# A change to a kernel

A Trainium2 kernel in raw Bass. Each change is traced through the code before it is run; then its result is given, and at the end why.

## The inputs

From the reference program:

~~~python
D_MODEL = 1024
BATCH = 1
SEQ = 1024
DEPTH = 1
PLE_DIM = 256
RWKV_WIDTH = 512
RWKV_HEAD = 64
RWKV_HEADS = RWKV_WIDTH // RWKV_HEAD
DECAY_LORA = 64
AAA_LORA = 64
GATE_LORA = 128
GMLP_WIDTH = D_MODEL - RWKV_WIDTH
GMLP_HEADS = 8
GMLP_HEAD = GMLP_WIDTH // GMLP_HEADS
CHUNK = 128
D_FF = 2816
RMS_EPS = 1e-6
LN_EPS = 1e-5
GN_EPS = 64e-5
RWKV_COLS = 3 * RWKV_WIDTH + DECAY_LORA + AAA_LORA + GATE_LORA
IN_COLS = RWKV_COLS + 2 * GMLP_WIDTH
RWKV_SPLITS = (RWKV_WIDTH, 2 * RWKV_WIDTH, 3 * RWKV_WIDTH,
               3 * RWKV_WIDTH + DECAY_LORA, 3 * RWKV_WIDTH + DECAY_LORA + AAA_LORA)
kernel_name = 'hybrid_rwkv7_chunked_gmlp_macaron_ple'
~~~

The reference program's inputs, by name, type and shape:

~~~text
x: float32 [1, 1024, 1024]
p: float32 [1, 1, 1024, 256]
norm_ffn1: float32 [1, 1024]
ffn1_w1: float32 [1, 1024, 2816]
ffn1_w3: float32 [1, 1024, 2816]
ffn1_w2: float32 [1, 2816, 1024]
norm_mix: float32 [1, 1024]
w_in: float32 [1, 1024, 2816]
shift_mu: float32 [1, 1792]
rwkv_w0: float32 [1, 512]
rwkv_w_decay: float32 [1, 64, 512]
rwkv_a0: float32 [1, 512]
rwkv_w_aaa: float32 [1, 64, 512]
rwkv_w_gate: float32 [1, 128, 512]
rwkv_k_k: float32 [1, 512]
rwkv_k_a: float32 [1, 512]
rwkv_r_k: float32 [1, 8, 64]
rwkv_gn_g: float32 [1, 512]
rwkv_gn_b: float32 [1, 512]
sgu_ln_g: float32 [1, 512]
sgu_ln_b: float32 [1, 512]
sgu_w_s: float32 [1, 8, 128, 128]
sgu_b_s: float32 [1, 8, 128]
w_out: float32 [1, 1024, 1024]
norm_ffn2: float32 [1, 1024]
ffn2_w1: float32 [1, 1024, 2816]
ffn2_w3: float32 [1, 1024, 2816]
ffn2_w2: float32 [1, 2816, 1024]
norm_ple: float32 [1, 1024]
w_ple_gate: float32 [1, 1024, 1024]
w_ple: float32 [1, 256, 1024]
norm_final: float32 [1024]
~~~

## The kernel

This version passes the check below. Parts that the changes do not touch are left out, as marked.

~~~python
from contextlib import ExitStack
import numpy as np
import concourse.bass as bass
from concourse import mybir
F32 = mybir.dt.float32
F32R = mybir.dt.float32r
U32 = mybir.dt.uint32
ALU = mybir.AluOpType
ACT = mybir.ActivationFunctionType
AX_X = mybir.AxisListType.X
P = 128
NB = 512
RAW_SLOTS = 3
SPLIT_SLOTS = 6
UNIT = 1024
# ... lines 16 to 30 left out
def build(nc, io, out):
# ... lines 32 to 34 left out
    KD = D // P
# ... lines 36 to 52 left out
    G = RWKV_HEADS = io["rwkv_r_k"].shape[1]
    HD = io["rwkv_r_k"].shape[2]
    RW = RWKV_HEADS * HD
    KR = RW // P
    C = P
    CHUNKS = T // C
    SHIFTED = io["shift_mu"].shape[1] // P
    ZT = IN_COLS // P
    LORA, GATE = SHIFTED - 2, SHIFTED - 1
    LEVELS = 6
    assert HD == 64 and RW == NB and io["sgu_w_s"].shape[1] == 8 and CHUNKS % 2 == 0
    with ExitStack() as ctx:
# ... lines 65 to 81 left out
        ident = sb("ident", [P, P])
# ... lines 83 to 96 left out
        psum = ctx.enter_context(nc.psum_tensor("psum", [P, 8, NB], F32))
# ... lines 98 to 113 left out
        gain_rows = nc.alloc_sbuf_tensor_at("gain_rows", [P, D], F32, offset=p_at - 2 * NB * 4)
# ... lines 115 to 117 left out
        assert HALVES * NB == T
        KB = 1024
        spaces = [[hid_at, nc.sbuf_usable_end],
                  [wH_at + 2 * UNIT * 4, wH_at + 6 * UNIT * 4],
                  [wL_at + 2 * UNIT * 4, wL_at + 6 * UNIT * 4],
                  [sq_at, sq_at + 8 * NB * 4],
# ... lines 124 to 127 left out
        def over(name, shape, dt=F32, space=None):
            size = int(np.prod(shape[1:])) * (1 if dt == mybir.dt.uint8 else 4)
            size = (size + 31) // 32 * 32
            for n in (range(len(spaces)) if space is None else space):
                if used[n] + size <= spaces[n][1]:
                    at = used[n]
                    used[n] += size
                    placed[name] = at
                    return nc.alloc_sbuf_tensor_at(name, shape, dt, offset=at)
            raise AssertionError(f"no room for {name}: {[(b - u) for (a, b), u in zip(spaces, used)]}")
        def within(name, shape, other, offset):
            return nc.alloc_sbuf_tensor_at(name, shape, F32, offset=placed[other] + offset)
# ... lines 140 to 145 stand in the diff
            w_gate = over("w_gate", [P, RW], F32, CONST)
            w0_rows = over("w0_rows", [P, RW], F32, CONST)
            gn_g = over("gn_g", [P, RW], F32, CONST)
            gn_b = over("gn_b", [P, RW], F32, CONST)
            ln_g = over("ln_g", [P, NB], F32, CONST)
            ln_b = over("ln_b", [P, NB], F32, CONST)
# ... lines 152 to 158 left out
            zc = over("zc", [P, SHIFTED, C + 1], F32, WORK)
            gc = over("gc", [P, 2 * KR, C], F32, WORK)
            zs = over("zs", [P, SHIFTED, C], F32, WORK)
            tanh_w = over("tanh_w", [P, C], F32, WORK)
            sig_g = over("sig_g", [P, C], F32, WORK)
            sig_w = over("sig_w", [P, RW], F32, WORK)
# ... lines 165 to 173 left out
            kpT = over("kpT", [P, KR, C], F32, WORK)
            rkT = over("rkT", [P, KR, C], F32, WORK)
# ... lines 176 to 182 stand in the diff
            g_nat = [over(f"g_nat{b}", [P, RW], F32, WORK) for b in range(2)]
            bonus = over("bonus", [P, 2, G], F32, WORK)
            kk_rn = over("kk_rn", [P, G], F32, WORK)
            nT = over("nT", [P, G, C], F32, WORK)
            xq = over("xq", [P, G, 2, C], F32, WORK)
# ... lines 188 to 195 stand in the diff
            yc = over("yc", [P, RW], F32, WORK)
            ysq = over("ysq", [P, RW], F32, WORK)
            bv = over("bv", [P, RW], F32, WORK)
            mean = over("mean", [P, G], F32, WORK)
            var = over("var", [P, G], F32, WORK)
# ... lines 201 to 203 left out
            vn = over("vn", [P, NB], F32, WORK)
# ... lines 205 to 210 left out
            merge_masks = (shape_masks[:, 7 * C + 2:7 * C + 2 + LEVELS * P].bitcast(U32)
# ... lines 212 to 244 left out
        def items(last):
            return [(0, 0), (1, 0), (0, 1), (1, 1)] if last else [(0, 0), (0, 1), (1, 0), (1, 1)]
        def frees(m, last):
            return (2 if m == 3 else 0) if last else m % 2
        if True:
# ... lines 250 to 262 left out
            PER = dict(
                z_loaded=16, g_loaded=16, shifted=6, lora_in=2, w_raw=1, a_raw=1, g_raw=1, w_biased=1,
                w_sig=1, a_ready=1, g_ready=1, decays=1, exps=5, kk_raw=2, kk_sums=1, kk_clamped=1,
# ... lines 266 to 274 stand in the diff
            def at(name, c, k=None):
                n = PER[name]
                return (c + 2) * n + (n if k is None else k)
# ... lines 278 to 287 left out
        def _(sp):
# ... lines 289 to 297 left out
            def load_chunk(c):
                sp.wait_ge(ev["shifted"], at("shifted", c - 1))
                sp.dma_start(zc[:], z_scratch[0:SHIFTED * P, bass.ds(c * C, C + 1)]
                             .rearrange("(k p) c -> p k c", p=P)).then_inc(ev["z_loaded"], 16)
                sp.wait_ge(ev["sgu"], at("sgu", c - 1))
                sp.dma_start(gc[:], z_scratch[SHIFTED * P:ZT * P, bass.ds(c * C + 1, C)]
                             .rearrange("(k p) c -> p k c", p=P)).then_inc(ev["g_loaded"], 16)
            for s in stages.values():
# ... lines 306 to 311 left out
                with sp.Fori(0, s.iters) as i:
                    for j in range(s.body):
                        u = i * s.body + (s.first + j)
                        sp.wait_ge(w_split, u + (1 + RAW_SLOTS - s.raw_ring))
                        slot = s.raw_at(j)
                        dst = raw[:, slot:slot + UNIT]
                        src = tile_source(s, i, j)
                        if len(src.shape) == 3:
                            dst = dst.rearrange("p (k c) -> p k c", c=P)
                        ready = raw_ready[s.name][j % s.raw_ring]
                        sp.dma_start(dst, src).then_inc(ready, 16)
# ... lines 323 to 331 left out
        def _(pool):
            pool.sem_inc(w_split, RAW_SLOTS)
            pool.memset(ident[:], 0.0).then_inc(made, 1)
# ... lines 335 to 368 left out
            def shift(c, tiles, k):
                n = tiles.stop - tiles.start
                mu0 = VECTORS["shift_mu"]
                mu = vecs[:, mu0 + tiles.start:mu0 + tiles.stop].unsqueeze(2).to_broadcast([P, n, C])
                pool.tensor_tensor(zs[:, tiles, :], zc[:, tiles, 0:C], zc[:, tiles, 1:C + 1],
                                   ALU.subtract).then_inc(ev["shifted"], 1)
                pool.wait_ge(ev["shifted"], at("shifted", c, k + 1))
                pool.tensor_tensor(zs[:, tiles, :], zs[:, tiles, :], mu, ALU.mult).then_inc(ev["shifted"], 1)
                pool.wait_ge(ev["shifted"], at("shifted", c, k + 2))
                pool.tensor_tensor(zs[:, tiles, :], zs[:, tiles, :], zc[:, tiles, 1:C + 1],
                                   ALU.add).then_inc(ev["shifted"], 1)
# ... lines 380 to 391 stand in the diff
                pool.wait_ge(ev["kk_unit"], at("kk_unit", c - 1))
                pool.wait_ge(ev["b_ready"], at("b_ready", c - 1))
                kz, rz = zs[:, KR:2 * KR, :], zs[:, 0:KR, :]
# ... lines 395 to 400 left out
                pool.tensor_tensor(kk_rn[:], kk_rn[:], neg_half[:].to_broadcast([P, G]),
# ... lines 402 to 416 left out
            def head_wide(x):
                return x.unsqueeze(2).to_broadcast([P, G, HD])
            def heads(x):
                return x.rearrange("p (h d) -> p h d", d=HD)
            def pool_tail(c, par):
                pool.wait_ge(ev["var"], at("var", c))
                pool.tensor_tensor(var[:], var[:], neg_half[:].to_broadcast([P, G]), ALU.pow).then_inc(ev["y_rs"], 1)
                pool.wait_ge(ev["y_rs"], at("y_rs", c))
                pool.tensor_tensor(heads(yc[:]), heads(yc[:]), head_wide(var[:]), ALU.mult).then_inc(ev["y_fin"], 1)
                for k, (op, other) in enumerate(((ALU.mult, gn_g), (ALU.add, gn_b), (ALU.add, bv),
                                                 (ALU.mult, g_nat[par]))):
# ... lines 428 to 433 stand in the diff
                    pool.tensor_tensor(x, x, ident[:].unsqueeze(1).to_broadcast([P, 4, C]),
                                       ALU.add).then_inc(ev["x_init"], 1)
# ... lines 436 to 442 stand in the diff
                                   ALU.mult).then_inc(ev["bv"], 1)
                if not last:
                    pool_front(c + 1)
            for s in stages.values():
                if s.name == "w_out":
                    pool.wait_ge(win["copied"], 4 + 2 * ZT)
                    for j in range(2):
# ... lines 450 to 455 stand in the diff
                        for b in range(2):
                            pool_rest(i * 2 + (1 + b), 1 - b, False, False)
# ... lines 458 to 488 left out
        def _(pe):
# ... lines 490 to 496 left out
            def turn_vecs():
                pe.wait_ge(made, 7)
                pe.wait_ge(const_ready, 16 * len(VECTORS))
                pe.transpose(psum[:, 0, 0:n_rows], vec_rows[:], ident[0:n_rows, 0:n_rows]).then_inc(vecs_turned, 1)
# ... lines 501 to 527 left out
            def ffn_products(name, st):
# ... lines 529 to 531 left out
                def group(i, first):
                    for f in range(2):
                        for h in range(HALVES):
                            for w in range(2):
# ... lines 536 to 538 left out
                                bank = 2 * h + w
# ... lines 540 to 553 left out
                    for h in range(HALVES):
                        pe.wait_ge(s["hid_ready"], i * 4 + (3 + h))
                        for d in range(KD):
                            bank = 4 + (h * KD + d) % 4
# ... lines 558 to 606 left out
            def turn_result():
                pe.wait_ge(norm["rooted"], in_norm("final", "rooted", 1))
                for t in range(TT):
                    if t == TT // 2:
                        result_sums(1)
                    for q in range(2):
                        bank = 4 + (2 * t + q) % 4
# ... lines 614 to 655 left out
            def turn_spatial():
                pe.wait_ge(mix_consts, 16 * MIX_CONSTS)
                for h in range(8):
                    m = pe.transpose(psum[:, 4 + h // 4, (h % 4) * P:(h % 4 + 1) * P], ws_rows[:, h, :], ident[:])
                    if h % 4 == 3:
                        m.then_inc(ws_turned, 1)
            def rows(h):
                return slice(HD * (h % 2), HD * (h % 2) + HD)
            def cols(h):
                return slice(HD * h, HD * h + HD)
            def head_at(slot):
                return 2 * (slot % 4) + slot // 4
            def mm(out, lhsT, rhs, start=True, stop=True):
                return pe.matmul(out, lhsT, rhs, start=start, stop=stop)
            def bank3(b):
                return psum[:, b, :].rearrange("p (k c) -> p k c", c=P)
            def pe_front(piece, c, par):
                if piece == 0:
                    pe.wait_ge(ev["lora_in"], at("lora_in", c, 1))
                    pe.wait_ge(ev["gram_used"], at("gram_used", c - 1, 9))
                    mm(psum[:, 4, :], tanh_w[0:64, :], w_lora[0:64, :]).then_inc(ev["w_raw"], 1)
                    pe.wait_ge(ev["gram_used"], at("gram_used", c - 1))
                    for k in range(KR):
                        m = mm(psum[:, 5, k * P:(k + 1) * P], w_lora[64:128, k * P:(k + 1) * P],
# ... lines 680 to 685 stand in the diff
                    pe.wait_ge(ev["sgu"], at("sgu", c - 1))
                    pe.wait_ge(ev["y_placed"], at("y_placed", c - 2))
                    for k in range(KR):
                        m = pe.transpose(psum[:, 7, k * P:(k + 1) * P], gc[:, KR + k, :], ident[:])
# ... lines 690 to 692 left out
                    for k in range(KR):
                        m = mm(psum[:, 4 + k // 2, (k % 2) * 2 * C:(k % 2 + 1) * 2 * C],
                               sig_w[:, k * P:(k + 1) * P], decay_sums)
                    m.then_inc(ev["decays"], 1)
                if piece == 2:
                    pe.wait_ge(ev["kk_raw"], at("kk_raw", c))
                    pe.wait_ge(ev["g_ready"], at("g_ready", c))
                    for k in range(KR):
                        m = mm(psum[:, 6, 2 * k:2 * k + 2], tmpT[:, k, :], head_cols)
                    m.then_inc(ev["kk_sums"], 1)
                if piece == 3:
                    pe.wait_ge(ev["kk_rn"], at("kk_rn", c))
                    for h in range(G):
                        m = mm(psum[rows(h), 6, (h // 2) * P:(h // 2 + 1) * P],
                               kk_rn[:, h:h + 1].to_broadcast([P, HD]), ident[:])
                    m.then_inc(ev["kk_spread"], 1)
                if piece == 4:
                    pe.wait_ge(ev["v_affine"], at("v_affine", c))
                    for h in range(8):
                        m = mm(psum[rows(h), 7, (h // 2) * P:(h // 2 + 1) * P], vn[:, cols(h)], wsT[:, h, :])
                    m.then_inc(ev["mixed"], 1)
                if piece == 5:
                    pe.wait_ge(ev["rk"], at("rk", c))
                    pe.wait_ge(ev["kk_unit"], at("kk_unit", c))
                    for k in range(KR):
                        m = mm(psum[:, 6, 2 * k:2 * k + 2], rkT[:, k, :], rk_heads[:, k, :])
                    m.then_inc(ev["bonus_raw"], 1)
            def pe_turn_y(c):
                pe.wait_ge(ev["y_fin"], at("y_fin", c))
                for k in range(KR):
                    m = pe.transpose(psum[:, 7, k * P:(k + 1) * P], yc[:, k * P:(k + 1) * P], ident[:])
                m.then_inc(ev["y_turned"], 1)
            def pe_turn_x(c, n):
                g = n % 2
                for h in range(4):
                    m = pe.transpose(psum[:, 2 * g, h * P:(h + 1) * P], xq[:, 4 * g + h, 0, :], ident[:])
# ... lines 729 to 767 stand in the diff
                               pr[rows(h), h // 2, :, :].rearrange("p a c -> p (a c)"))
# ... lines 769 to 782 stand in the diff
                        m.then_inc(ev["y"], 1)
# ... lines 784 to 800 stand in the diff
                        if lev < LEVELS - 1:
# ... lines 802 to 836 stand in the diff
                    pe_front(piece, 0, 0)
                pe_rest(0, 0, True, False)
# ... lines 839 to 854 left out
        def _(act):
            def half(h):
                return slice(h * NB, (h + 1) * NB)
# ... lines 858 to 868 left out
            def place_x(h):
                for t in range(h * (TT // 2), (h + 1) * (TT // 2)):
                    act.wait_ge(x_turned, 2 * t + 2)
                    act.activation(hT[:, 4:8, t * P:(t + 1) * P],
                                   psum[:, 4 + 2 * (t % 2) + 1, :].rearrange("p (k c) -> p k c", c=P),
                                   ACT.Copy).then_inc(x_used_act, 1)
# ... lines 875 to 887 left out
            def hidden(name, st):
                s = ffn[name]
                def group(i, first):
                    for f in range(2):
                        for h in range(HALVES):
# ... lines 893 to 898 left out
                            act.activation(hidH[:, f, half(h)], hid[:, h, :], ACT.Copy).then_inc(s["high"], 1)
# ... lines 900 to 905 left out
            def split_p():
                for t in range(TT):
                    act.wait_ge(pT["turned"], t + 1)
                    act.activation(pTH[:, :, t * P:(t + 1) * P],
                                   psum[:, 6 + t % 2, 0:PLE].rearrange("p (k c) -> p k c", c=P),
                                   ACT.Copy).then_inc(pT["high"], 1)
# ... lines 912 to 925 left out
            def load_mix_consts():
# ... lines 927 to 939 left out
                for dst, src in loads:
                    act.dma_start(dst, src).then_inc(mix_consts, 16)
# ... lines 942 to 952 left out
            def act_front(piece, c, par):
                if piece == 0:
                    act.wait_ge(ev["shifted"], at("shifted", c, 3))
                    act.activation(tanh_w[0:64, :], zs[0:64, LORA, :], ACT.Tanh).then_inc(ev["lora_in"], 1)
                    act.activation(sig_g[:], zs[:, GATE, :], ACT.Sigmoid).then_inc(ev["lora_in"], 1)
                    act.wait_ge(ev["a_raw"], at("a_raw", c))
# ... lines 959 to 962 left out
                        m = act.activation(aT[:, k, :], psum[:, 5, k * P:(k + 1) * P], ACT.Sigmoid,
                                           bias=vecs[:, a0 + k:a0 + k + 1])
                    m.then_inc(ev["a_ready"], 1)
                    act.wait_ge(ev["w_biased"], at("w_biased", c))
                    act.activation(sig_w[:], sig_w[:], ACT.Sigmoid).then_inc(ev["w_sig"], 1)
                    act.wait_ge(ev["g_raw"], at("g_raw", c))
                    act.activation(g_nat[par][:], psum[:, 6, :], ACT.Copy).then_inc(ev["g_ready"], 1)
                    act.wait_ge(ev["g_loaded"], at("g_loaded", c))
                    act.activation(gc[:], gc[:], ACT.Gelu).then_inc(ev["gelu"], 1)
                if piece == 2:
                    act.wait_ge(ev["decays"], at("decays", c))
                    act.wait_ge(ev["pr_ready"], at("pr_ready", c - 1))
                    act.wait_ge(ev["b_ready"], at("b_ready", c - 1))
                    act.wait_ge(ev["k_ready"], at("k_ready", c - 1))
# ... lines 977 to 980 left out
                    act.activation(tiles(e_in[:]), incl, ACT.Exp).then_inc(ev["exps"], 1)
                    act.activation(tiles(e_ex[:]), excl, ACT.Exp).then_inc(ev["exps"], 1)
                    act.activation(tiles(e_neg[:]), incl, ACT.Exp, scale=-1.0).then_inc(ev["exps"], 1)
                    act.activation(e_mid[:, par, :].rearrange("p (b k) -> p b k", k=2),
                                   excl[:, :, :, 0], ACT.Exp, scale=-1.0).then_inc(ev["exps"], 1)
                    act.activation(e_end[:, par, :].rearrange("p (b k) -> p b k", k=2),
                                   incl[:, :, :, C - 1], ACT.Exp).then_inc(ev["exps"], 1)
            def by_parity(x):
                return x.rearrange("p (k e d) -> p e k d", e=2, d=HD)
            def parities(bank):
                return psum[:, bank:bank + 2, 0:NB // 2].rearrange("p e (k d) -> p e k d", d=HD)
            def act_place_y(c):
                act.wait_ge(ev["y_turned"], at("y_turned", c))
                act.activation(y_out[:, 0:KR, bass.ds(c * C, C)],
                               psum[:, 7, :].rearrange("p (k c) -> p k c", c=P),
                               ACT.Copy).then_inc(ev["y_placed"], 1)
            def act_copy_xt(c, n):
                g = n % 2
                act.wait_ge(ev["xt"], at("xt", c, n + 1))
# ... lines 1000 to 1010 stand in the diff
                        act.wait_ge(ev["y"], at("y", c, n + 1))
                        act.activation(yb[:, 4 * g:4 * g + 4, :],
                                       psum[:, 2 * g, :].rearrange("p (h c) -> p h c", c=P),
                                       ACT.Copy).then_inc(ev["y_copied"], 1)
                    if lev == 1 and not first:
                        act_place_y(c - 1)
                    if not last:
                        act_front(lev, c + 1, 1 - par)
# ... lines 1019 to 1029 stand in the diff
                for piece in range(6):
                    act_front(piece, 0, 0)
                act_rest(0, 0, True, False)
# ... lines 1033 to 1037 left out
                for h in range(HALVES):
                    for k in range(KD):
                        if h == 0 and k == 0:
                            act.wait_ge(ev["y_placed"], at("y_placed", CHUNKS - 1))
                            act.wait_ge(ev["sgu"], at("sgu", CHUNKS - 1))
                            act.wait_ge(ev["y_turned"], at("y_turned", CHUNKS - 1))
                            act.wait_ge(ev["y_fin"], at("y_fin", CHUNKS - 1))
                        act.activation(aH[:, k, half(h)], y_out[:, k, half(h)], ACT.Copy).then_inc(y_high, 1)
# ... lines 1046 to 1081 left out
        def _(dve):
# ... lines 1083 to 1096 left out
            def sum_square(name, n, hk, slot, h, first):
# ... lines 1098 to 1101 left out
                dve.tensor_tensor(sq[:, slot, :], hk, hk, ALU.mult).then_inc(tile_squared, 1)
                dve.wait_ge(tile_squared, n + in_tiles(name, 0))
                dve.wait_ge(tile_summed, n + in_tiles(name, -1))
                dve.tensor_tensor(sums[:, h, :], sums[:, h, :], sq[:, slot, :], ALU.add).then_inc(tile_summed, 1)
# ... lines 1106 to 1172 left out
            def gate_adds(st):
                def group(i, first, last):
                    for m, (j, h) in enumerate(items(last)):
                        s = silu[:, m % 2, :]
                        dve.wait_ge(gate["done"], i * 4 + (m + 1))
                        if frees(m, last):
                            dve.sem_inc(w_free, frees(m, last))
# ... lines 1180 to 1217 left out
            def dve_front(piece, c, par):
# ... lines 1219 to 1232 left out
                if piece == 2:
                    dve.wait_ge(ev["kk_sums"], at("kk_sums", c))
                    dve.tensor_scalar(kk_rn[:], psum[:, 6, 0:G], 1e-24, None, ALU.max).then_inc(ev["kk_clamped"], 1)
# ... lines 1236 to 1238 left out
                if piece == 3:
# ... lines 1240 to 1242 left out
                    dve.wait_ge(ev["exps"], at("exps", c, 3))
                    dve.tensor_tensor(prT[par][:, :, 1, :], rz, e_in[:], ALU.mult).then_inc(ev["pr_ready"], 1)
                    dve.wait_ge(ev["kk_unit"], at("kk_unit", c))
                    dve.tensor_tensor(prT[par][:, :, 0, :], kkT[:], e_ex[:], ALU.mult).then_inc(ev["pr_ready"], 1)
                    dve.tensor_tensor(tmpT[:], kkT[:], aT[:], ALU.mult).then_inc(ev["kk_a"], 1)
                if piece == 4:
                    dve.wait_ge(ev["kk_a"], at("kk_a", c))
                    dve.wait_ge(ev["gram"], at("gram", c - 1))
                    dve.scalar_tensor_tensor(out=bT[:], in0=tmpT[:], scalar=-1.0, in1=e_neg[:],
                                             op0=ALU.mult, op1=ALU.mult).then_inc(ev["b_ready"], 1)
                    dve.wait_ge(ev["kp"], at("kp", c))
                    dve.tensor_tensor(kT[:], kpT[:], e_neg[:], ALU.mult).then_inc(ev["k_ready"], 1)
                    dve.wait_ge(ev["mixed"], at("mixed", c))
                    dve.tensor_tensor(mixed[:], bank7, b_s[:], ALU.add).then_inc(ev["mixed_b"], 1)
                    dve.wait_ge(ev["mixed_b"], at("mixed_b", c))
                    dve.tensor_tensor(y_out[:, KR:2 * KR, bass.ds(c * C, C)], mixed[:], gc[:, 0:KR, :],
                                      ALU.mult).then_inc(ev["sgu"], 1)
                if piece == 5:
# ... lines 1261 to 1290 stand in the diff
                    for g in range(2):
                        n = 2 * lev + g
                        dve.wait_ge(ev["delta"], at("delta", c, n + 1))
                        dve.sem_inc(delta_seen, 1)
                        dve.copy_predicated(xq[:, 4 * g:4 * g + 4, 0, :],
                                            merge_masks[:, lev, :].unsqueeze(1).to_broadcast([P, 4, C]),
                                            psum[:, 2 * g + 1, :].rearrange("p (h c) -> p h c", c=P)
# ... lines 1298 to 1311 stand in the diff
                    dve.wait_ge(ev["s_sum"], at("s_sum", c))
# ... lines 1313 to 1319 stand in the diff
                dve.tensor_scalar(mean[:], mean[:], 1.0 / HD, None, ALU.mult).then_inc(ev["mean"], 1)
                dve.wait_ge(ev["mean"], at("mean", c))
                if not first:
# ... lines 1323 to 1329 stand in the diff
                dve.wait_ge(ev["ysq"], at("ysq", c))
                dve.tensor_reduce(var[:], ysq[:].rearrange("p (h d) -> p h d", d=HD), AX_X, ALU.add
                                  ).then_inc(ev["var"], 1)
                dve.wait_ge(ev["var"], at("var", c, 1))
                dve.tensor_scalar(var[:], var[:], 1.0 / HD, 64e-5, ALU.mult, ALU.add).then_inc(ev["var"], 1)
# ... lines 1335 to 1348 left out
            def add_w_out(st):
                def group(i, first, last):
                    for n, (j, h) in enumerate(items(last)):
                        dve.wait_ge(w_out_done, i * 4 + (n + 1))
                        if frees(n, last):
                            dve.sem_inc(w_free, frees(n, last))
# ... lines 1355 to 1388 left out
def shape_constants(P=128, levels=6):
# ... lines 1390 to 1401 left out
def kernel(**inputs):
# ... lines 1403 to 1407 left out
    for name in _INS:
        a = np.ascontiguousarray(inputs[name])
        arrays[f"in_{name}"] = a
        io[name] = nc.dram_tensor(f"in_{name}", a.shape, mybir.dt.from_np(a.dtype), kind="ExternalInput").ap()
    arrays["in_masks"] = shape_constants()
    io["masks"] = nc.dram_tensor("in_masks", arrays["in_masks"].shape, F32, kind="ExternalInput").ap()
# ... lines 1414 to 1416 left out
~~~

## The check

Each version is built for the chip and then run in the instruction-level simulator with its race detector on. The run must end, and the outputs must be finite and agree with the reference within bounds. A version can fail by a data race, a semaphore race, a deadlock, NaN or inf, wrong values, a read of memory that it has not written, or a refusal by the build. The simulator fills memory that was never written with NaN and refuses most reads of bytes that still belong to an earlier tile.

## Change 1, to the kernel above

~~~diff
--- before.py
+++ after.py
@@ -140,6 +140,7 @@
         if True:
             CONST = (1, 2, 0)
             WORK = (4, 3, 2, 1, 5, 0)
+            LATE = (3, 2, 1, 5, 0)
             zout = over("zout", [P, 2, T + 1], F32, (0,))
             shape_masks = over("shape_masks", [P, io["masks"].shape[1]], F32, CONST)
             w_lora = over("w_lora", [P, RW], F32, CONST)
@@ -176,7 +177,7 @@
             prT = [over(f"prT{b}", [P, KR, 2, C], F32, WORK) for b in range(2)]
             bT = over("bT", [P, KR, C], F32, WORK)
             kT = over("kT", [P, KR, C], F32, WORK)
-            p_nat = over("p_nat", [P, RW], F32, WORK)
+            gv = over("gv", [P, RW], F32, WORK)
             b_nat = over("b_nat", [P, RW], F32, WORK)
             k_nat = over("k_nat", [P, RW], F32, WORK)
             v_nat = over("v_nat", [P, RW], F32, WORK)
@@ -188,8 +189,6 @@
             mq = over("mq", [P, G, 2, C], F32, WORK)
             xT = over("xT", [P, G, C], F32, WORK)
             yb = over("yb", [P, G, C], F32, WORK)
-            tpT = within("tpT", [P, KR, C], "xT", 0)
-            gv = within("gv", [P, RW], "yb", 0)
             u_nat = within("u_nat", [P, RW], "yb", RW * 4)
             state = over("state", [P, KR, HD], F32, WORK)
             state_sum = over("state_sum", [P, KR, HD], F32, WORK)
@@ -266,9 +265,9 @@
                 kk_rn=1, kk_spread=1, kk_unit=1, pr_ready=2, kk_a=1, b_ready=1, kp=3, k_ready=1,
                 rk=1, bonus_raw=1, bonus=1, gelu=1, v_turned=1, v_stats=1, v_mv=1, v_ve=1, v_rs=1,
                 v_norm=1, v_affine=2, mixed=1, mixed_b=1, sgu=1,
-                nat_turned=4, nat_act=2, nat_dve=2, gram=10, gram_used=10, x_init=2,
+                nat_turned=3, nat_copied=3, gram=10, gram_used=10, x_init=2,
                 xt=12, xt_copied=12, y=12, y_copied=12, delta=12, x_upd=12, bv=1,
-                tp=1, tp_copied=1, gmk=1, gmk_copied=1, u=1, u_copied=1, s_new=1, y_raw=1,
+                gmk=1, gmk_copied=1, u=1, u_copied=1, s_new=1, y_raw=1,
                 s_sum=1, carry=1, state=1, mean=2, yc=1, ysq=1, var=2, y_rs=1, y_fin=5,
                 y_turned=1, y_placed=1)
             ev = {k: sem("c_" + k) for k in PER}
@@ -380,12 +379,13 @@
             def wide(name, k=KR):
                 v = VECTORS[name]
                 return vecs[:, v:v + k].unsqueeze(2).to_broadcast([P, k, C])
+            def pool_lora(c):
+                pool.wait_ge(ev["z_loaded"], at("z_loaded", c))
+                pool.wait_ge(ev["a_raw"], at("a_raw", c - 1))
+                shift(c, slice(LORA, SHIFTED), 0)
             def pool_front(c):
-                pool.wait_ge(ev["z_loaded"], at("z_loaded", c))
                 pool.wait_ge(ev["nat_turned"], at("nat_turned", c - 1))
                 pool.wait_ge(ev["pr_ready"], at("pr_ready", c - 1))
-                pool.wait_ge(ev["a_raw"], at("a_raw", c - 1))
-                shift(c, slice(LORA, SHIFTED), 0)
                 pool.wait_ge(ev["k_ready"], at("k_ready", c - 1))
                 shift(c, slice(0, LORA), 3)
                 pool.wait_ge(ev["shifted"], at("shifted", c))
@@ -428,6 +428,8 @@
                     pool.wait_ge(ev["y_fin"], at("y_fin", c, k + 1))
                     pool.tensor_tensor(yc[:], yc[:], other[:], op).then_inc(ev["y_fin"], 1)
             def pool_rest(c, par, first, last):
+                if not last:
+                    pool_lora(c + 1)
                 for g in range(2):
                     pool.wait_ge(ev["gram_used"], at("gram_used", c, 2 * g + 2))
                     x = xq[:, 4 * g:4 * g + 4, 0, :]
@@ -436,7 +438,7 @@
                 if not first:
                     pool_tail(c - 1, 1 - par)
                 pool.wait_ge(ev["bonus"], at("bonus", c))
-                pool.wait_ge(ev["nat_dve"], at("nat_dve", c))
+                pool.wait_ge(ev["nat_copied"], at("nat_copied", c))
                 if not first:
                     pool.wait_ge(ev["y_fin"], at("y_fin", c - 1))
                 pool.tensor_tensor(heads(bv[:]), heads(v_nat[:]), head_wide(bonus[:, par, :]),
@@ -450,6 +452,7 @@
                         pool.wait_ge(z_stored[j], 16 * (1 + ZT // 2))
                     pool.wait_ge(ws_placed, 2)
                     pool.memset(state[:], 0.0).then_inc(mix_made, 1)
+                    pool_lora(0)
                     pool_front(0)
                     pool_rest(0, 0, True, False)
                     with pool.Fori(0, CHUNKS // 2 - 1) as i:
@@ -680,6 +683,7 @@
                                zs[64:128, LORA, :])
                     m.then_inc(ev["a_raw"], 1)
                     pe.wait_ge(ev["lora_in"], at("lora_in", c))
+                    pe.wait_ge(ev["gmk_copied"], at("gmk_copied", c - 1))
                     mm(psum[:, 6, :], sig_g[:], w_gate[:]).then_inc(ev["g_raw"], 1)
                 if piece == 1:
                     pe.wait_ge(ev["gelu"], at("gelu", c))
@@ -729,39 +733,36 @@
                 m.then_inc(ev["xt"], 1)
             def pe_rest(c, par, first, last):
                 pr = prT[par]
-                pe.wait_ge(ev["pr_ready"], at("pr_ready", c))
+                NAT = (1, 3, 0)
                 pe.wait_ge(ev["b_ready"], at("b_ready", c))
                 pe.wait_ge(ev["k_ready"], at("k_ready", c))
-                pe.wait_ge(ev["s_sum"], at("s_sum", c - 1))
-                pe.wait_ge(ev["yc"], at("yc", c - 1))
-                for n, src in enumerate((lambda k: pr[:, k, 0, :], lambda k: bT[:, k, :],
-                                         lambda k: kT[:, k, :], lambda k: zs[:, 2 * KR + k, :])):
+                for n, src in enumerate((lambda k: bT[:, k, :], lambda k: kT[:, k, :],
+                                         lambda k: zs[:, 2 * KR + k, :])):
                     for k in range(KR):
-                        m = pe.transpose(psum[:, n, k * P:(k + 1) * P], src(k), ident[:])
+                        m = pe.transpose(psum[:, NAT[n], k * P:(k + 1) * P], src(k), ident[:])
                     m.then_inc(ev["nat_turned"], 1)
-                pe.wait_ge(ev["exps"], at("exps", c))
+                pe.wait_ge(ev["pr_ready"], at("pr_ready", c))
+                for q, bank in enumerate((2, 1, 3, 0)):
+                    if q >= 1:
+                        pe.wait_ge(ev["nat_copied"], at("nat_copied", c, q))
+                    for e in range(2):
+                        h = head_at(2 * q + e)
+                        m = mm(psum[:, bank, e * 2 * C:(e + 1) * 2 * C], bT[rows(h), h // 2, :],
+                               pr[rows(h), h // 2, :, :].rearrange("p a c -> p (a c)"))
+                    m.then_inc(ev["gram"], 1)
                 pe.wait_ge(ev["bonus"], at("bonus", c))
                 pe.wait_ge(ev["mixed_b"], at("mixed_b", c))
-                for q in range(4):
-                    for e in range(2):
-                        h = head_at(2 * q + e)
-                        m = mm(psum[:, 4 + q, e * 2 * C:(e + 1) * 2 * C], bT[rows(h), h // 2, :],
-                               pr[rows(h), h // 2, :, :].rearrange("p a c -> p (a c)"))
-                    m.then_inc(ev["gram"], 1)
-                pe.wait_ge(ev["nat_act"], at("nat_act", c, 1))
+                pe.wait_ge(ev["s_sum"], at("s_sum", c - 1))
                 for q in range(2):
-                    if q == 1:
-                        pe.wait_ge(ev["nat_dve"], at("nat_dve", c, 1))
                     for e in range(4):
                         h = head_at(4 * q + e)
-                        m = mm(psum[:, q, e * P:(e + 1) * P], pr[rows(h), h // 2, 0, :], bT[rows(h), h // 2, :])
+                        m = mm(psum[:, 6 + q, e * P:(e + 1) * P], pr[rows(h), h // 2, 0, :], bT[rows(h), h // 2, :])
                     m.then_inc(ev["gram"], 1)
-                pe.wait_ge(ev["nat_act"], at("nat_act", c))
-                pe.wait_ge(ev["nat_dve"], at("nat_dve", c))
-                for q in range(4):
-                    bank = 2 + q
-                    if q >= 2:
-                        pe.wait_ge(ev["gram_used"], at("gram_used", c, q - 1))
+                pe.wait_ge(ev["exps"], at("exps", c))
+                pe.wait_ge(ev["yc"], at("yc", c - 1))
+                for q, bank in enumerate((4, 5, 3, 1)):
+                    if q == 2:
+                        pe.wait_ge(ev["gram_used"], at("gram_used", c, 3))
                     for e in range(2):
                         h = head_at(2 * q + e)
                         m = mm(psum[:, bank, e * 2 * C:(e + 1) * 2 * C], kT[rows(h), h // 2, :],
@@ -769,14 +770,20 @@
                     m.then_inc(ev["gram"], 1)
                 for g in range(2):
                     pe.wait_ge(ev["x_init"], at("x_init", c, g + 1))
-                    pe.wait_ge(ev["gram_used"], at("gram_used", c, 5 if g == 0 else 7))
+                    pe.wait_ge(ev["gram_used"], at("gram_used", c, 4))
                     pe_turn_x(c, g)
+                pe.wait_ge(ev["gram_used"], at("gram_used", c))
+                pe.wait_ge(ev["state"], at("state", c - 1))
+                for slot in range(G):
+                    h = head_at(slot)
+                    o = psum[:, 6 + h % 2, cols(h // 2)]
+                    mm(o, mq[:, slot, 0, :], v_nat[:, cols(h)], True, False)
+                    m = mm(o, pr[rows(h), h // 2, 0, :], state[rows(h), h // 2, :], False, True)
+                m.then_inc(ev["gmk"], 1)
                 for lev in range(LEVELS):
                     for g in range(2):
                         n = 2 * lev + g
                         pe.wait_ge(ev["xt_copied"], at("xt_copied", c, n + 1))
-                        if lev == 0:
-                            pe.wait_ge(ev["gram_used"], at("gram_used", c, 6))
                         for e in range(4):
                             h = 4 * g + e
                             m = mm(psum[:, 2 * g, e * P:(e + 1) * P], nT[:, h, :], xq[:, h, 0, :])
@@ -784,17 +791,21 @@
                     for g in range(2):
                         n = 2 * lev + g
                         pe.wait_ge(ev["y_copied"], at("y_copied", c, n + 1))
-                        if lev == 0:
-                            pe.wait_ge(ev["gram_used"], at("gram_used", c, 8))
                         for e in range(4):
                             h = 4 * g + e
                             m = mm(psum[:, 2 * g + 1, e * P:(e + 1) * P], xT[:, h, :], yb[:, h, :])
                         m.then_inc(ev["delta"], 1)
                     if lev == 1 and not first:
-                        pe.wait_ge(ev["mixed_b"], at("mixed_b", c))
+                        pe.wait_ge(ev["gmk_copied"], at("gmk_copied", c))
                         pe_turn_y(c - 1)
                     if not last:
                         pe_front(lev, c + 1, 1 - par)
+                    if lev == LEVELS - 1:
+                        pe.wait_ge(ev["exps"], at("exps", c + (0 if last else 1)))
+                        pe.wait_ge(ev["mixed_b"], at("mixed_b", c + (0 if last else 1)))
+                        if last:
+                            pe.wait_ge(ev["y_placed"], at("y_placed", c - 1))
+                        pe_outputs_start(pr)
                     for g in range(2):
                         n = 2 * lev + g
                         pe.wait_ge(ev["x_upd"], at("x_upd", c, n + 1))
@@ -802,35 +813,27 @@
                             pe_turn_x(c, n)
                 for slot in range(G):
                     h = head_at(slot)
-                    m = mm(psum[rows(h), 0, (h // 2) * P:(h // 2 + 1) * P], p_nat[:, cols(h)], xq[:, slot, 0, :])
-                m.then_inc(ev["tp"], 1)
-                pe.wait_ge(ev["gram_used"], at("gram_used", c))
-                for slot in range(G):
-                    h = head_at(slot)
-                    m = mm(psum[:, 1, cols(h)], mq[:, slot, 0, :], v_nat[:, cols(h)])
-                m.then_inc(ev["gmk"], 1)
-                pe.wait_ge(ev["gmk_copied"], at("gmk_copied", c))
-                pe.wait_ge(ev["tp_copied"], at("tp_copied", c))
-                pe.wait_ge(ev["state"], at("state", c - 1))
-                for slot in range(G):
-                    h = head_at(slot)
-                    o = psum[:, 2 + h % 2, cols(h // 2)]
-                    mm(o, xq[:, slot, 0, :], gv[:, cols(h)], True, False)
-                    m = mm(o, tpT[rows(h), h // 2, :], state[rows(h), h // 2, :], False, True)
+                    m = mm(psum[:, 2 * (h % 2), cols(h // 2)], xq[:, slot, 0, :], gv[:, cols(h)])
                 m.then_inc(ev["u"], 1)
                 pe.wait_ge(ev["u_copied"], at("u_copied", c))
                 for h in range(G):
-                    o = psum[rows(h), 2, (h // 2) * HD:(h // 2 + 1) * HD]
-                    mm(o, b_nat[:, cols(h)], u_nat[:, cols(h)], True, False)
-                    m = mm(o, k_nat[:, cols(h)], v_nat[:, cols(h)], False, True)
+                    m = mm(psum[rows(h), 7, (h // 2) * HD:(h // 2 + 1) * HD], b_nat[:, cols(h)], u_nat[:, cols(h)],
+                           False, h >= G - 2)
                 m.then_inc(ev["s_new"], 1)
                 for slot in range(G):
                     h = head_at(slot)
-                    o = psum[:, h % 2, cols(h // 2)]
-                    mm(o, pr[rows(h), h // 2, 1, :], state[rows(h), h // 2, :], True, False)
-                    mm(o, xq[:, slot, 1, :], u_nat[:, cols(h)], False, False)
-                    m = mm(o, mq[:, slot, 1, :], v_nat[:, cols(h)], False, True)
+                    m = mm(psum[:, 4 + h % 2, cols(h // 2)], xq[:, slot, 1, :], u_nat[:, cols(h)],
+                           False, slot % 4 == 3)
                 m.then_inc(ev["y_raw"], 1)
+            def pe_outputs_start(pr):
+                for slot in range(G):
+                    h = head_at(slot)
+                    o = psum[:, 4 + h % 2, cols(h // 2)]
+                    mm(o, pr[rows(h), h // 2, 1, :], state[rows(h), h // 2, :], slot % 4 == 0, False)
+                    mm(o, mq[:, slot, 1, :], v_nat[:, cols(h)], False, False)
+                for h in range(G):
+                    mm(psum[rows(h), 7, (h // 2) * HD:(h // 2 + 1) * HD], k_nat[:, cols(h)], v_nat[:, cols(h)],
+                       h < 2, False)
             def pe_mix():
                 pe.wait_ge(mix_made, 4)
                 for piece in range(6):
@@ -1000,11 +1003,15 @@
                 act.activation(xT[:, 4 * g:4 * g + 4, :], psum[:, 2 * g, :].rearrange("p (h c) -> p h c", c=P),
                                ACT.Copy).then_inc(ev["xt_copied"], 1)
             def act_rest(c, par, first, last):
-                for n, (bank, dst) in enumerate(((0, p_nat), (2, k_nat))):
-                    act.wait_ge(ev["nat_turned"], at("nat_turned", c, bank + 1))
-                    act.activation(dst[:], psum[:, bank, :], ACT.Copy).then_inc(ev["nat_act"], 1)
+                for n, (bank, dst) in enumerate(((1, b_nat), (3, k_nat), (0, v_nat))):
+                    act.wait_ge(ev["nat_turned"], at("nat_turned", c, n + 1))
+                    if n == 2:
+                        act.wait_ge(ev["bv"], at("bv", c - 1))
+                    act.activation(dst[:], psum[:, bank, :], ACT.Copy).then_inc(ev["nat_copied"], 1)
                 for g in range(2):
                     act_copy_xt(c, g)
+                act.wait_ge(ev["gmk"], at("gmk", c))
+                act.activation(by_parity(gv[:]), parities(6), ACT.Copy).then_inc(ev["gmk_copied"], 1)
                 for lev in range(LEVELS):
                     for g in range(2):
                         n = 2 * lev + g
@@ -1019,11 +1026,10 @@
                     if lev < LEVELS - 1:
                         for g in range(2):
                             act_copy_xt(c, 2 * lev + 2 + g)
-                act.wait_ge(ev["tp"], at("tp", c))
-                act.activation(tpT[:], psum[:, 0, :].rearrange("p (k c) -> p k c", c=P),
-                               ACT.Copy).then_inc(ev["tp_copied"], 1)
                 act.wait_ge(ev["u"], at("u", c))
-                act.activation(by_parity(u_nat[:]), parities(2), ACT.Copy).then_inc(ev["u_copied"], 1)
+                act.activation(by_parity(u_nat[:]), psum[:, 0:4, 0:NB // 2]
+                               .rearrange("p (e b) (k d) -> p e b k d", b=2, d=HD)[:, :, 0], ACT.Copy
+                               ).then_inc(ev["u_copied"], 1)
                 act.wait_ge(ev["yc"], at("yc", c))
                 act.activation(ysq[:], yc[:], ACT.Square).then_inc(ev["ysq"], 1)
             def act_mix():
@@ -1261,30 +1267,25 @@
                     dve.wait_ge(ev["bonus_raw"], at("bonus_raw", c))
                     dve.tensor_copy(bonus[:, par, :], psum[:, 6, 0:G]).then_inc(ev["bonus"], 1)
             def dve_rest(c, par, first, last):
-                for n, (bank, dst) in enumerate(((1, b_nat), (3, v_nat))):
-                    dve.wait_ge(ev["nat_turned"], at("nat_turned", c, bank + 1))
-                    if n == 1:
-                        dve.wait_ge(ev["bv"], at("bv", c - 1))
-                    dve.tensor_copy(dst[:], psum[:, bank, :]).then_inc(ev["nat_dve"], 1)
                 k = 0
-                for q in range(4):
+                for q, bank in enumerate((2, 1, 3, 0)):
                     k += 1
                     dve.wait_ge(ev["gram"], at("gram", c, k))
                     dve.tensor_tensor(xq[:, 2 * q:2 * q + 2, :, :].rearrange("p h a c -> p h (a c)"),
-                                      psum[:, 4 + q, :].rearrange("p (h c) -> p h c", h=2),
+                                      psum[:, bank, :].rearrange("p (h c) -> p h c", h=2),
                                       band_incl.unsqueeze(1).to_broadcast([P, 2, 2 * C]),
                                       ALU.mult).then_inc(ev["gram_used"], 1)
                 for q in range(2):
                     k += 1
                     dve.wait_ge(ev["gram"], at("gram", c, k))
-                    dve.tensor_tensor(nT[:, 4 * q:4 * q + 4, :], psum[:, q, :].rearrange("p (h c) -> p h c", c=P),
+                    dve.tensor_tensor(nT[:, 4 * q:4 * q + 4, :], psum[:, 6 + q, :].rearrange("p (h c) -> p h c", c=P),
                                       lower.unsqueeze(1).to_broadcast([P, 4, C]),
                                       ALU.mult).then_inc(ev["gram_used"], 1)
-                for q in range(4):
+                for q, bank in enumerate((4, 5, 3, 1)):
                     k += 1
                     dve.wait_ge(ev["gram"], at("gram", c, k))
                     dve.tensor_tensor(mq[:, 2 * q:2 * q + 2, :, :].rearrange("p h a c -> p h (a c)"),
-                                      psum[:, 2 + q, :].rearrange("p (h c) -> p h c", h=2),
+                                      psum[:, bank, :].rearrange("p (h c) -> p h c", h=2),
                                       strict_incl.unsqueeze(1).to_broadcast([P, 2, 2 * C]),
                                       ALU.mult).then_inc(ev["gram_used"], 1)
                 for lev in range(LEVELS):
@@ -1298,14 +1299,12 @@
                                             ).then_inc(ev["x_upd"], 1)
                     if not last:
                         dve_front(lev, c + 1, 1 - par)
-                dve.wait_ge(ev["gmk"], at("gmk", c))
-                dve.tensor_copy(gv[:], psum[:, 1, :]).then_inc(ev["gmk_copied"], 1)
                 if not last:
                     dve.wait_ge(ev["exps"], at("exps", c + 1))
                     dve.tensor_tensor(carry[:], e_end[:, par, :], e_mid[:, 1 - par, :],
                                       ALU.mult).then_inc(ev["carry"], 1)
                 dve.wait_ge(ev["s_new"], at("s_new", c))
-                dve.tensor_tensor(state_sum[:], state[:], psum[:, 2, 0:KR * HD].rearrange("p (k d) -> p k d", d=HD),
+                dve.tensor_tensor(state_sum[:], state[:], psum[:, 7, 0:KR * HD].rearrange("p (k d) -> p k d", d=HD),
                                   ALU.add).then_inc(ev["s_sum"], 1)
                 dve.wait_ge(ev["y_raw"], at("y_raw", c))
                 if not last:
@@ -1313,7 +1312,7 @@
                     dve.wait_ge(ev["carry"], at("carry", c))
                     dve.tensor_tensor(state[:], state_sum[:], carry[:].unsqueeze(2).to_broadcast([P, KR, HD]),
                                       ALU.mult).then_inc(ev["state"], 1)
-                y4 = psum[:, 0:2, 0:NB // 2].rearrange("p e (k d) -> p e k d", d=HD)
+                y4 = psum[:, 4:6, 0:NB // 2].rearrange("p e (k d) -> p e k d", d=HD)
                 dve.tensor_reduce(mean[:].rearrange("p (e k) -> p e k", e=2), y4, AX_X,
                                   ALU.add).then_inc(ev["mean"], 1)
                 dve.wait_ge(ev["mean"], at("mean", c, 1))
@@ -1323,7 +1322,7 @@
                     dve.wait_ge(ev["y_turned"], at("y_turned", c - 1))
                 for e in range(2):
                     m = dve.tensor_tensor(yc[:].rearrange("p (k e d) -> p e k d", e=2, d=HD)[:, e],
-                                          psum[:, e, 0:NB // 2].rearrange("p (k d) -> p k d", d=HD),
+                                          psum[:, 4 + e, 0:NB // 2].rearrange("p (k d) -> p k d", d=HD),
                                           mean[:, e * KR:(e + 1) * KR].unsqueeze(2).to_broadcast([P, KR, HD]),
                                           ALU.subtract)
                 m.then_inc(ev["yc"], 1)
~~~

### Trace

1. Hunks in order.
- `LATE` tuple is added; nothing printed uses it.
- `p_nat` becomes `gv`, same shape and position in `over`; `tpT` (inside `xT`) and the old `gv` (inside `yb`) go.
- `PER`: `nat_turned=3`, `nat_copied=3`; `nat_act`, `nat_dve`, `tp`, `tp_copied` go.
- Pool: `pool_lora(c)` is split from `pool_front` and runs for c+1 at the head of `pool_rest(c)`, and once for chunk 0.
- PE front piece 0: wait on `gmk_copied` c-1 before bank 6.
- `pe_rest`: transposes into banks 1, 3, 0; first grams in 2, 1, 3, 0; second in 6, 7; third in 4, 5, 3, 1; `gmk` in 6, 7 now adds P times state; `u` in 0, 2; `pe_outputs_start` opens sums in 4, 5, 7 that `s_new` and `y_raw` finish.
- ACT: three nat copies, the `gv` copy, `u` from banks 0 and 2.
- DVE: nat copies and `gv` copy go; banks renumbered.

2. Space and names. `gv` is [P, RW] F32 in `p_nat`'s place, so every later address is unchanged. `u_nat` still lies in `yb`. No printed use of `p_nat` or `tpT` remains.

3. Do the new semaphores have a starting value? `at(name, 0)` with n=1 is 3, although chunk 0 gives one increment, so every `PER` name needs a base of 2n, here 2. The lines giving it are left out. The need is the same for all names, and `ev = {k: sem("c_" + k) for k in PER}` is generic. `nat_copied` at (c, q) is 3(c+2)+q: in chunk 0 values 7, 8, 9 follow the three ACT copies.

4. Algebra. Before, u = X^T(gv) + (p_nat^T X)^T S. Now gv = M v + P S, with `pr[rows(h), h // 2, 0, :]` as lhsT giving P S, and u = X^T gv. These are equal. S is ready: `pe.wait_ge(ev["state"], at("state", c - 1))` precedes gmk. Each gmk slot starts and finishes before the next start, so a bank-wide clear of bits loses nothing.

5. Do the sums in banks 4, 5, 7 survive? Slots 0..3 are heads 0, 2, 4, 6 in bank 4; slots 4..7 are 1, 3, 5, 7 in bank 5. `slot % 4 == 0` starts the first write of each bank only; the others find clear bits and overwrite, then add. In bank 7, h=0 starts rows 0-63 and h=1 rows 64-127. The Trainium skill's PSUM page gives clearing per bank and quadrant and allows one `first_mm` followed by groups on disjoint columns. Between this and `s_new`/`y_raw` PE writes only banks 0 and 2 (`u`), since front piece 5 has already run and no x transpose follows level 5. The sums survive.

6. Row tiles. K=64 products with rows 0-63 (even heads) and 64-127 (odd heads) must not meet unordered in one bank. First grams: even in 2, 1, odd in 3, 0. Second: even 6, odd 7. Third: even 4, 5, odd 3, 1. Bank 1 changes from even to odd only after `gram_used` 3 is awaited, beyond its own 2. Banks 6/7, and 4/5 in the output sums, split by `h % 2`. No unordered mixture is found.

7. Bank reuse at the start of chunk c. Banks 1, 3 were last read by `copy_predicated`, awaited as `x_upd` 12 of c-1; banks 0, 2 by the u copy, awaited as `u_copied`. Gram q=1 (bank 1) waits for nat copy 1 (b_nat, bank 1), q=2 (bank 3) for copy 2, q=3 (bank 0) for copy 3. Bank 2 needs none. Banks 6, 7: `bonus`, `mixed_b`, `s_sum` c-1 come first. Banks 4, 5: `exps` c and `yc` c-1. Could the removed early `s_sum` and `yc` waits matter to banks 0-3? State and y no longer live there.

8. Later in the chunk. x transposes need banks 0, 2: `gram_used` 4 is awaited. The full `gram_used` before gmk covers nT, the mq reads of banks 3, 1 before `delta`, and banks 6, 7. The `gv` copy reads 6 and 7; bank 6 is next written by `g_raw` of c+1 after `gmk_copied` c, and bank 7 by later front pieces or by `pe_turn_y`, which waits for it too. `pe_outputs_start` waits `exps` and `mixed_b` of c+1; in the last chunk `exps`, `mixed_b` of c and `y_placed` c-1. For a middle chunk, `mixed` of c+1 came after v-turning, which waited `y_placed` c-1. All bank readers are ordered.

9. SBUF reuse. `b_nat`, `k_nat`, `v_nat` are rewritten by ACT after `nat_turned` of c; PE matmuls complete in program order, as the TensorE page says, so PE reads of c-1 have finished. Pool's read of `v_nat` is covered by `bv` c-1. PE's reads of all three follow its wait for nat copy 3. Old `gv` is read by `u` c-1, before gmk c. `state` is rewritten only after `y_raw` c. `bT` is rewritten after `gram` c in full, whose ten groups include every read of bT and kT; the other `prT` buffer is rewritten after DVE passed `y_raw` c-1.

10. Is `pool_lora` now too early? It writes zs tiles LORA and GATE for c+1 while PE may still transpose zs tiles 2KR.. of c. Those are disjoint: `slice(LORA, SHIFTED)` is 12..13. The main shift keeps its `nat_turned` and `k_ready` waits. PE's read of LORA is covered by `a_raw` c. `a_raw` waits only `lora_in` 1, so is ACT's `sig_g` read of GATE ordered? `kk_sums` c follows `g_ready` c, which follows `g_raw`, which waited full `lora_in`. The clamp on DVE follows `kk_sums`, and Pool's `kk_rn` power in `pool_front(c)` consumes the clamp; its wait is among left-out lines. Pool reaches `pool_lora(c+1)` after that, so the order holds given that wait.

11. Is zc sound? `load_chunk(c+1)` waits all six `shifted` of c, the last of them given in `pool_front(c)`. In chunk 0, `pool_rest(0)` waits for z of chunk 1, which needs only that and `sgu` -1; no x_init is needed. The main shift of c+1 reads the same zc before its six increments are complete, so the load of c+2 cannot overwrite it.

12. Deadlock. ACT order: nat copies, xt copies 0 and 1, then gmk. PE order: nat, grams, xt 0 and 1, gmk, levels. These agree. ACT's wait on `bv` c-1 needs Pool's tail c-2 and `nat_copied` c-1, all earlier. At level 5 PE waits `exps` c+1 (ACT level 2) and `mixed_b` c+1 (DVE level 4, after `mixed` from PE level 4): all earlier than the wait. `kp` of c+1 needs `pool_front(c+1)`, which follows `y_fin` c-1 and `bv` c; neither depends on PE past level 1. DVE's yc c waits `y_turned` c-1, at PE level 1. No cycle closes.

13. Operand checks. The u copy takes banks `(e b)` with b=0, hence 0 and 2, matching `2 * (h % 2)`; its shape [P, 2, 4, 64] equals `by_parity(u_nat[:])`. The gv copy uses `parities(6)`, banks 6:8, matching `6 + h % 2`. `y4` and yc read 4 and 5, the state sum 7. After the last chunk, a y transpose to bank 7 waits `y_fin`, which follows DVE's `s_sum`.

14. Weighing. No fault was found. The riskiest new access is the split accumulation in banks 4, 5 and 7 beside next-chunk front work; `pe.wait_ge(ev["mixed_b"], at("mixed_b", c + (0 if last else 1)))` and the matching `exps` wait close it. What remains is the left-out waits around `kk_clamped` and the generic base values. The forecast is a pass.

Verdict before the run: it passes the check (chance of passing: 86 in 100).

### Result

The version failed with a data race.

~~~text
RaceCondition: Single-core race (core 0)
WRITE(g_nat0_93) without proper synchronization with prior op READ(g_nat0_93) which is Pool instruction #270, but this WRITE is only synchronized with Pool instructions through #264.
Prior Instruction I-814 :  PL TensorTensor wait:S[c_y_fin]>=R[Pool_tmp_811] out=[dt.float32@yc_105_set:[[512, 128], [1, 512]]] in=[dt.float32@yc_105_set:[[512, 128], [1, 512]], dt.float32@g_nat0_93_set:[[512, 128], [1, 512]]] op=AluOpType.mult  update:S[c_y_fin]++1
Current Instruction I-5930 : ACT Activation wait:S[c_g_raw]>=R[Activation_tmp_5918] out=[dt.float32@g_nat0_93_set:[[512, 128], [1, 512]]] in=[dt.float32@psum_set+3072:[[4096, 128], [1, 512]], 0, 1, 0] func=ActivationFunctionType.Copy  update:S[c_g_ready]++1
~~~

## Trying a fix

Prior op: Pool instruction #270, the last `y_fin` multiply of `pool_tail(c - 1, 1 - par)`, reading `g_nat0`. Current op: ACT's copy after `g_raw`, in `act_front(0, c + 1, 1 - par)`, overwriting that buffer. With two buffers, chunks c-1 and c+1 share one. Before the change, `lora_in` of c+1 needed `shifted` of c+1 from `pool_front(c + 1)`, behind the tail. Now `pool_lora(c + 1)` heads `pool_rest`, so `g_raw` no longer implies the tail. ACT still knows of both `x_init` adds through `xt`; `y_rs` and five `y_fin` multiplies and adds follow, matching #264 plus six. With the two buffers kept, a repair must order the copy after all five `y_fin` of its chunk minus two. Waiting at the copy keeps `pool_lora` early. The tail's other operands and `bv` keep their own waits.

~~~diff
--- before.py
+++ after.py
@@ -970,4 +970,5 @@
                     act.activation(sig_w[:], sig_w[:], ACT.Sigmoid).then_inc(ev["w_sig"], 1)
                     act.wait_ge(ev["g_raw"], at("g_raw", c))
+                    act.wait_ge(ev["y_fin"], at("y_fin", c - 2))
                     act.activation(g_nat[par][:], psum[:, 6, :], ACT.Copy).then_inc(ev["g_ready"], 1)
                     act.wait_ge(ev["g_loaded"], at("g_loaded", c))
~~~

The fifth `y_fin` of c-2 completes Pool's read of the buffer before ACT rewrites it, for both parities. For chunks 0 and 1 the counts are 5 and 10, likely met by the starting value. No cycle should close: that tail needs `var` and `x_init`, both produced without this copy, and ACT has already issued the level's `y_copied`. The remaining risk is another order lost with the early `pool_lora`, hidden by this first report. Chance of passing: 85 in 100.

The patched version passed the check.

The run confirms that ordering ACT's copy after the tail's five `y_fin` removes the reported race, and the check finds no second fault behind it; the patched version was not run on a chip. The patch cures the fault, since the fifth increment belongs to the conflicting read itself. ACT's copy, and the Gelu queued behind it, are held until Pool's tail ends. The same wait on PE before `g_raw` would also order the copy, but would hold PE. That the starting value meets the counts 5 and 10 was a guess at left-out lines, which the passing run bears out.

## Why change 1 failed

Before a buffer is overwritten, its earlier readers on other engines must be ordered first, directly or through a chain of waits. The rule comes from the message; the Trainium skill's overview also calls unsynchronised concurrent access to one memory a real hazard. In the first kernel the LORA/GATE shift's place behind `pool_tail` gave that order. On a chip, an early write would give chunk c-2 the gate of chunk c (not run).

The trace in hindsight. The forecast was wrong. Step 10 asked only whether `pool_lora` writes `zs` too early. It did not ask what the old place of that shift had ordered for ACT. Step 9 listed SBUF reuse and left out `g_nat`, so step 14's "No fault was found" rested on an incomplete list. Step 9 also puts every read of `bT` and `kT` in the ten `gram` groups; the `nat_turned` transposes read them too, but earlier on the PE queue, so the order it draws there holds.

The printed lines raise the question, though a few lines of `act_front` and `dve_front` are left out. Setting `act.activation(g_nat[par][:], psum[:, 6, :], ACT.Copy)` beside `(ALU.mult, g_nat[par])` in `pool_tail`, and following the printed waits back from the copy, shows no `y_fin` of the tail among them. The later chain through `y_turned` comes too late: PE runs `pe_front(0, ...)` at level 0 and reaches `pe_turn_y(c - 1)` only at level 1. The new `gmk_copied` wait is ACT's own signal and says nothing of the tail.

The bank recounts in steps 5 to 8 agree with the printed code.

To carry over. When a producer is moved earlier on its queue, list the work it used to follow there. For each buffer that work reads or writes, check that an engine woken by the producer's semaphore, directly or through others, is still ordered after that work before it overwrites the buffer or reads what that work wrote.
